# A change to a kernel

A Trainium2 kernel in raw Bass. Each change is traced through the code before it is run; then its result is given, and at the end why.

## The inputs

From the reference program:

~~~python
D_MODEL = 1024
BATCH = 1
SEQ = 1024
DEPTH = 2
DEC_BATCH = 1
DEC_SEQ = 512
PAST_LEN = 128
GRID_W = 64
NA_HEADS = 8
NA_HEAD_DIM = 64
NA_WIN_ROWS = 8
NA_WIN_COLS = 16
NA_W = NA_HEADS * NA_HEAD_DIM
CONV_CH = 512
CONV_WIDTH = 31
MLA_HEADS = 8
MLA_NOPE = 64
MLA_ROPE = 32
MLA_V = 64
Q_LORA = 256
KV_LORA = 128
ROPE_THETA = 10000.0
ATTN_BLOCK = 128
MLA_W = MLA_HEADS * MLA_V
FNET_GROUPS = 4
FNET_GROUP_DIM = 128
FNET_W = FNET_GROUPS * FNET_GROUP_DIM
PLE_DIM = 256
EPS = 1e-6
N_EVEN = (DEPTH + 1) // 2
N_ODD = DEPTH // 2
EVEN_SPLITS = (NA_W, NA_W, NA_W, NA_W, CONV_CH, CONV_CH, CONV_CH)
ODD_SPLITS = (Q_LORA, KV_LORA, MLA_ROPE, MLA_W, FNET_W, FNET_W)
EVEN_IN = sum(EVEN_SPLITS)
ODD_IN = sum(ODD_SPLITS)
kernel_name = "hybrid_natten_conformer_mla_fnet_encoder"
_drawn_inputs = setup_inputs
def setup_inputs(seed: int = 0) -> dict:
    key = jax.random.key(seed)
    ks = jax.random.split(key, 24)
    f32 = jnp.float32
    def nrm(k, shape, fan_in):
        return jax.random.normal(k, shape, f32) * (fan_in ** -0.5)
    def gain(k, shape):
        return 1.0 + 0.02 * jax.random.normal(k, shape, f32)
    return {
        "x_prompt": jax.random.normal(ks[0], (BATCH, SEQ, D_MODEL), f32),
        "x_sample": jax.random.normal(ks[1], (DEC_BATCH, DEC_SEQ, D_MODEL), f32),
        "p_prompt": jax.random.normal(ks[2], (DEPTH, BATCH, SEQ, PLE_DIM), f32),
        "p_sample": jax.random.normal(ks[3], (DEPTH, DEC_BATCH, DEC_SEQ, PLE_DIM), f32),
        "g_pre": gain(ks[4], (DEPTH, D_MODEL)),
        "g_post": gain(ks[5], (DEPTH, D_MODEL)),
        "w_ple": nrm(ks[6], (DEPTH, PLE_DIM, D_MODEL), PLE_DIM),
        "w_ple_gate": nrm(ks[7], (DEPTH, D_MODEL, D_MODEL), D_MODEL),
        "w_in_e": nrm(ks[8], (N_EVEN, D_MODEL, EVEN_IN), D_MODEL),
        "rpb": 0.1 * jax.random.normal(ks[9], (N_EVEN, NA_HEADS, 2 * NA_WIN_ROWS - 1, 2 * NA_WIN_COLS - 1), f32),
        "dw_w": nrm(ks[10], (N_EVEN, CONV_WIDTH, CONV_CH), CONV_WIDTH),
        "dw_b": 0.02 * jax.random.normal(ks[11], (N_EVEN, CONV_CH), f32),
        "cln_g": gain(ks[12], (N_EVEN, CONV_CH)),
        "cln_b": 0.02 * jax.random.normal(ks[13], (N_EVEN, CONV_CH), f32),
        "w_out_e": nrm(ks[14], (N_EVEN, NA_W + CONV_CH, D_MODEL), NA_W + CONV_CH),
        "w_in_o": nrm(ks[15], (N_ODD, D_MODEL, ODD_IN), D_MODEL),
        "q_norm_g": gain(ks[16], (N_ODD, Q_LORA)),
        "kv_norm_g": gain(ks[17], (N_ODD, KV_LORA)),
        "w_uq": nrm(ks[18], (N_ODD, Q_LORA, MLA_HEADS * (MLA_NOPE + MLA_ROPE)), Q_LORA),
        "w_ukv": nrm(ks[19], (N_ODD, KV_LORA, MLA_HEADS * (MLA_NOPE + MLA_V)), KV_LORA),
        "w_out_o": nrm(ks[20], (N_ODD, MLA_W + FNET_W, D_MODEL), MLA_W + FNET_W),
    }
def setup_inputs(seed=0):
    import zlib
    import numpy as np
    out = dict(_drawn_inputs(seed))
    spreads = {}
    factors = {'g_post': 2.951,
     'rpb': 3.265,
     'cln_g': 3.467,
     'cln_b': 3.714,
     'q_norm_g': 8.0,
     'kv_norm_g': 8.0}
    for name, (base, spread) in spreads.items():
        noise = np.random.default_rng([zlib.crc32(name.encode()), seed]).standard_normal(out[name].shape)
        drawn = base * np.exp(spread * noise) if base else spread * noise
        out[name] = __import__('jax').numpy.asarray(drawn.astype(out[name].dtype))
    for name, factor in factors.items():
        out[name] = (out[name] * factor).astype(out[name].dtype)
    return out
~~~

## The kernel

This version passes the check below. Parts that the changes do not touch are left out, as marked.

~~~python
import math
from contextlib import ExitStack
import concourse.bass as bass
from concourse import mybir
import numpy as np
F32 = mybir.dt.float32
F32R = mybir.dt.float32r
ALU = mybir.AluOpType
ACT = mybir.ActivationFunctionType
AX = mybir.AxisListType
P = 128
D = 1024
SEQS = (1024, 512)
TOK = sum(SEQS)
NT = TOK // P
NB = TOK // 512
KC = D // P
HALF = 512
HEADS = 8
DH = 64
# ... lines 21 to 23 left out
TAPS = 31
# ... lines 25 to 28 left out
QCOLS = PAIRCOLS // 4
# ... lines 30 to 35 left out
PIDX = {n: i for i, n in enumerate(PAIRS)}
QBASE = [4 * i for i in range(len(PAIRS) + 1)]
THREE = ((0, 0), (0, 1), (1, 0))
class Ctx:
# ... lines 40 to 49 left out
    def end(self):
# ... lines 51 to 54 left out
    def sem(self, name):
        s = self.nc.alloc_semaphore(name=name)
        self.sems.append(s)
        return s
# ... lines 59 to 81 left out
    def region(self, start):
        return Region(self.nc, start)
    def sb(self, name, shape, dt=F32):
        return self.stack.enter_context(self.nc.sbuf_tensor(name, shape, dt))
# ... lines 86 to 90 left out
class Region:
    def __init__(self, nc, start):
        self.nc, self.at = nc, start
    def sb(self, name, shape, dt=F32):
        off = -(-self.at // 32) * 32
        self.at = off + 4 * math.prod(shape[1:])
        return self.nc.alloc_sbuf_tensor_at(name, list(shape), dt, offset=off)
def tiles_of(ap, t):
    return ap[t * P:(t + 1) * P, :]
def load_quarter(g, sp, n):
    pair = max(i for i in range(len(PAIRS)) if QBASE[i] <= n)
    off = (n - QBASE[pair]) * QCOLS
# ... lines 103 to 106 left out
def split_quarter(g, pool, n):
    pair = max(i for i in range(len(PAIRS)) if QBASE[i] <= n)
    off = (n - QBASE[pair]) * QCOLS
    hi = g.W[0][:, pair % 2, off:off + QCOLS]
    lo = g.W[1][:, pair % 2, off:off + QCOLS]
# ... lines 112 to 116 left out
def high_quarter(g, act, n):
    pair = max(i for i in range(len(PAIRS)) if QBASE[i] <= n)
    off = (n - QBASE[pair]) * QCOLS
    act.wait_ge(g.raw_loaded[n % 2], 16 * (n // 2 + 1))
    act.copy(g.W[0][:, pair % 2, off:off + QCOLS], g.raw[:, n % 2, :]).then_inc(g.w_hi, 1)
def low_quarter(g, pool, n):
    pair = max(i for i in range(len(PAIRS)) if QBASE[i] <= n)
    off = (n - QBASE[pair]) * QCOLS
# ... lines 125 to 167 left out
def in_even(g, na, os):
    nc = g.nc
    names = ["u0", "u1", "q", "v", "k", "ga", "gb"]
    sb = g.region(g.after_rows).sb
# ... lines 172 to 198 left out
    ps = st.enter_context(nc.psum_tensor("ie_ps", [P, 6, HALF], F32))
# ... lines 200 to 376 left out
    def _(act):
# ... lines 378 to 400 left out
        for u, kd in enumerate(kinds):
# ... lines 402 to 425 left out
            else:
# ... lines 427 to 429 left out
                dst = stage_hi[:, s % 4].bitcast(F32) if kd == "v" else stage_hi[:, s % 4]
                act.activation(by_tile(n, dst), from_rows(n, ps[:, u % 6]), ACT.Copy, scale=SCALE[n]).then_inc(ev_act, 1)
    @g.cur.vector
    def _(dve):
# ... lines 434 to 468 left out
        def conv_step(cc, s):
            base = (TAPS + 1) * cc + s
# ... lines 471 to 484 left out
        def low_unit(u):
# ... lines 486 to 489 left out
            dst, src = by_tile(n, stage[:, sl]), from_rows(n, ps[:, u % 6])
# ... lines 491 to 564 left out
NG = NT // 2
# ... lines 566 to 615 left out
NA_QPOS = [4 * b + cb for b, cb in NA_TILE]
# ... lines 617 to 631 left out
        sem = lambda n: g.sem("na_" + n)
# ... lines 633 to 664 left out
def natten(g, even, rows, os):
    nc = g.nc
    with ExitStack() as st:
        region = g.region(g.base)
        sb = lambda name, shape, dt=F32: region.sb("na_" + name, shape, dt)
# ... lines 670 to 678 left out
        S = sb("s", [P, 3, 384])
# ... lines 680 to 684 left out
        ps_s = st.enter_context(nc.psum_tensor("na_ps_s", [P, 2, HALF], F32))
# ... lines 686 to 688 left out
        sem = lambda n: g.sem("na_" + n)
# ... lines 690 to 696 left out
        hi, lo, weighed, copied, back, inverted, normed = [sem(n) for n in ("hi", "lo", "weighed", "copied", "back", "inverted", "normed")]
# ... lines 698 to 785 left out
        def _(pe):
            def scores(j):
# ... lines 788 to 797 left out
                dst = ps_s[:, j % 2, 0:P * n].rearrange("p (r k) -> p r k", k=P)
# ... lines 799 to 856 left out
        def _(act):
# ... lines 858 to 868 left out
            def copy(u):
                act.wait_ge(weighed, u + 1)
                if u >= 2:
                    act.wait_ge(back, u - 1)
                act.copy(pv_sb[:, u % 2], ps_pv[:, 0:256]).then_inc(copied, 1)
# ... lines 874 to 882 left out
        def _(dve):
# ... lines 884 to 895 left out
            def low(u):
# ... lines 897 to 899 left out
                dve.tensor_tensor(at(1), ps_t[:, u % 2, :, 0:n], at(0).bitcast(F32), ALU.subtract).then_inc(lo, 1)
            def norm(u):
# ... lines 902 to 911 left out
                t0, t1 = NA_QPOS[2 * i], NA_QPOS[2 * i + 1]
                dve.tensor_tensor(out[:, hp % 2, t0:t1 + 1:t1 - t0, h % 2 * DH:h % 2 * DH + DH],
                                  ps_back[:, 0:P].rearrange("p (a d) -> p a d", a=2),
                                  rinv[:, u % 2].rearrange("p (a o) -> p a o", o=1).broadcast_to([P, 2, DH]),
                                  ALU.mult).then_inc(normed, 1)
# ... lines 917 to 924 left out
        g.end()
def rows_turned(pe, src, dst, ident, n):
    for k in range(n):
        tr = pe.transpose(dst[:, k * P:(k + 1) * P], src[:, k * P:(k + 1) * P], ident)
    return tr
class OutRows:
    def __init__(self, g, l):
        self.g, self.l = g, l
        region = g.region(OP_ROWS)
        self.inb = region.sb(f"op{l}_in", [P, 2, 4, HALF])
        self.end = region.at
        before = len(g.sems)
        sem = lambda n: g.sem(f"op{l}_{n}")
        self.rows_in = [sem("rows_in0"), sem("rows_in1")]
        self.side_in = [sem(f"side_in{i}") for i in range(4)]
        self.hi, self.lo = sem("hi"), sem("lo")
        self.sems = g.sems[before:]
        self.first = g.region(g.base + 4 * HALF).sb(f"op{l}_first", [P, 2, TOK]) if l else None
# ... lines 943 to 946 left out
    def load_side(self, sp, t):
        if self.l:
            dst, src = self.side(t).rearrange("p (c t) -> p c t", c=4), self.g.dmix[:, :, t * P:(t + 1) * P].rearrange("c p t -> p c t")
        else:
            dst, src = self.side(t), tiles_of(self.g.gate_b, t)
        sp.dma_start(dst, src).then_inc(self.side_in[t % 4], 16)
# ... lines 953 to 965 left out
    def first_high(self, act):
        act.wait_ge(self.side_in[0], 32)
        for a in range(2):
            act.copy(self.g.XT[0][:, 2 * a:2 * a + 2, 0:HALF], self.block(a)).then_inc(self.hi, 2)
    def first_low(self, dve):
        for a in range(2):
            dve.wait_ge(self.hi, 2 * a + 2)
            dve.tensor_tensor(self.g.XT[1][:, 2 * a:2 * a + 2, 0:HALF], self.block(a),
                              self.g.XT[0][:, 2 * a:2 * a + 2, 0:HALF].bitcast(F32), ALU.subtract).then_inc(self.lo, 2)
class Ple:
# ... lines 976 to 987 left out
        sem = lambda n: g.sem(pre + n)
# ... lines 989 to 998 left out
    def split_weights(self, pool, c):
        hi, lo = self.w[c]
# ... lines 1001 to 1003 left out
        pool.tensor_tensor(lo[:], self.w_raw[:], hi[:].bitcast(F32), ALU.subtract).then_inc(self.w_split, 1)
    def split_rows(self, pool, u):
        hi, lo = [x[:, u % 2] for x in self.p]
# ... lines 1007 to 1011 left out
        pool.tensor_tensor(lo, self.p_raw[:, u % 2], hi.bitcast(F32), ALU.subtract).then_inc(self.p_split, 1)
# ... lines 1013 to 1015 left out
def out_proj(g, l, rows, ple):
# ... lines 1017 to 1019 left out
    with ExitStack() as st:
        inb, rows_in, side_in, hi, lo = rows.inb, rows.rows_in, rows.side_in, rows.hi, rows.lo
        mix = g.region(rows.end).sb(pre + "mix", [P, 2, HALF])
        region = g.region(rows.end + 8 * D)
        sb = lambda name, shape, dt=F32: region.sb(pre + name, shape, dt)
# ... lines 1025 to 1028 left out
        ps = st.enter_context(nc.psum_tensor(pre + "ps", [P, 8, HALF], F32))
        sem = lambda n: g.sem(pre + n)
# ... lines 1031 to 1107 left out
        def _(pool):
            def mix_a(t):
# ... lines 1110 to 1113 left out
                pool.tensor_tensor(mix[:, s], inb[:, s, 0], inb[:, s, 1], ALU.mult).then_inc(mixed, 1)
# ... lines 1115 to 1132 left out
        def _(act):
            def half_hi(kind, t):
# ... lines 1135 to 1141 left out
                act.copy(g.XT[0][:, k0:k0 + 4, t * P:(t + 1) * P], src.rearrange("p (k c) -> p k c", c=P)).then_inc(hi, 1)
            def split_hi(t):
                act.wait_ge(turned, TURNS + t + 1)
                act.copy(g.XT[0][:, :, t * P:(t + 1) * P], full_at(t).rearrange("p (k c) -> p k c", c=P)).then_inc(hi, 1)
            def evict(t):
# ... lines 1147 to 1150 left out
                act.copy(ost[:, t % 2], src).then_inc(staged, 1)
# ... lines 1152 to 1172 left out
        def _(dve):
            def half_lo(kind, t):
# ... lines 1175 to 1178 left out
                dve.tensor_tensor(at(1), src.rearrange("p (k c) -> p k c", c=P), at(0).bitcast(F32), ALU.subtract).then_inc(lo, 1)
            def split_lo(t):
                at = lambda part: g.XT[part][:, :, t * P:(t + 1) * P]
                dve.wait_ge(hi, 2 * NT + t + 1)
                dve.tensor_tensor(at(1), full_at(t).rearrange("p (k c) -> p k c", c=P), at(0).bitcast(F32), ALU.subtract).then_inc(lo, 1)
# ... lines 1184 to 1187 left out
            for step in range(NT + 2):
                if step < NT:
# ... lines 1190 to 1197 left out
                    dve.scalar_tensor_tensor(x1[:, HALF:D], product_at(NT + t), r, gpost[:, HALF:D], ALU.mult, ALU.mult).then_inc(x1_rows, 1)
                    dve.scalar_tensor_tensor(x1[:, 0:HALF], orl[:, s], r, gpost[:, 0:HALF], ALU.mult, ALU.mult).then_inc(x1_rows, 1)
# ... lines 1200 to 1261 left out
        g.end()
def gate(g, l, ple, od, os, spent):
    nc = g.nc
    pre = f"gt{l}_"
    dst = g.x2 if l == 0 else g.y
    with ExitStack() as st:
        region = g.region(OP_ROWS)
        sb = lambda name, shape, dt=F32: region.sb(pre + name, shape, dt)
# ... lines 1270 to 1277 left out
        ps = st.enter_context(nc.psum_tensor(pre + "ps", [P, 2, HALF], F32))
        ps_t = st.enter_context(nc.psum_tensor(pre + "ps_t", [P, 2, D], F32))
        sem = lambda n: g.sem(pre + n)
# ... lines 1281 to 1288 left out
        def copy_h(act, t):
            act.wait_ge(turned, t + 1)
            act.copy(od.rows[:, :, t * P:(t + 1) * P], ps_t[:, t % 2].rearrange("p (k c) -> p k c", c=P)).then_inc(copied, 1)
# ... lines 1292 to 1298 left out
        def _(sp):
# ... lines 1300 to 1319 left out
            for u in range(U):
# ... lines 1321 to 1336 left out
                sp.dma_start(tiles_of(dst, t)[:, c * HALF:(c + 1) * HALF], x2[:, u % 3]).then_inc(stored[u % 3], 16)
# ... lines 1338 to 1374 left out
        def _(act):
            for done in g.x1_out:
                act.wait_ge(*done)
            for u in range(U + 3):
                if u < U:
# ... lines 1380 to 1384 left out
                    act.activation(th[:, u % 2], ps[:, u % 2], ACT.Tanh, scale=0.5).then_inc(tanhed, 1)
# ... lines 1386 to 1400 left out
        def _(dve):
            def h_row(t):
# ... lines 1403 to 1409 left out
                dve.scalar_tensor_tensor(h[:, t % 2, 0:HALF], h[:, t % 2, 0:HALF], r, gpre[:, 0:HALF], ALU.mult, ALU.mult).then_inc(h_rows, 1)
                dve.scalar_tensor_tensor(h[:, t % 2, HALF:D], x2[:, u % 3], r, gpre[:, HALF:D], ALU.mult, ALU.mult).then_inc(h_rows, 1)
            for u in range(U + 3):
                if u < U:
# ... lines 1414 to 1421 left out
                    dve.scalar_tensor_tensor(x2[:, s], th[:, u % 2], 1.0, ps_p[:, u % 2], ALU.add, ALU.mult).then_inc(x2_rows, 1)
                    dve.wait_ge(x2_rows, 2 * u + 1)
                    dve.scalar_tensor_tensor(x2[:, s], x2[:, s], 0.5, x1[:, s], ALU.mult, ALU.add).then_inc(x2_rows, 1)
# ... lines 1425 to 1458 left out
        g.end()
# ... lines 1460 to 1467 left out
HTOK = HT * P
# ... lines 1469 to 1473 left out
class Latents:
    def __init__(self, g):
        self.L = [g.region(g.base + 30720 * i).sb(f"la_{n}_part", [P, 3, TOK], F32R) for i, n in enumerate(("hi", "lo"))]
        self.kr = g.region(g.base + 151552).sb("la_kr", [P, 3, P])
        self.done = g.sem("la_done")
class OddRows:
    def __init__(self, g):
        self.g = g
        at = lambda off, name, *shape, dt=F32: g.region(g.base + off).sb("io_" + name, [P, *shape], dt)
# ... lines 1483 to 1485 left out
        self.S = {"S2": at(73728, "s2", 4, HTOK), "S4": at(86016, "s4", 4, HTOK), "S3": at(98304, "s3", 4, HTOK)}
# ... lines 1487 to 1492 left out
        sem = lambda n: g.nc.alloc_semaphore(name="io_" + n)
        self.hi, self.lo, self.mm = sem("hi"), sem("lo"), sem("mm")
# ... lines 1495 to 1512 left out
    def high(self, act, e):
        if self.slot_used(e):
            act.wait_ge(self.mm, self.slot_used(e))
        act.copy(self.part(0, e), self.source(e)).then_inc(self.hi, 1)
    def low(self, dve, e):
        dve.wait_ge(self.hi, e + 1)
        dve.tensor_tensor(self.part(1, e), self.source(e), self.part(0, e).bitcast(F32), ALU.subtract).then_inc(self.lo, 1)
# ... lines 1520 to 1527 left out
class OddSums:
# ... lines 1529 to 1540 left out
    def first_sums(self, pool, s):
        b11, b12, b21, b22 = [self.g.raw_tiles[:, i] for i in range(4)]
        pool.wait_ge(self.raw_in, 32 * (s + 1))
        pool.tensor_tensor(b22, b22, b12, ALU.subtract).then_inc(self.summed, 1)
        pool.wait_ge(self.summed, 4 * s + 1)
        pool.tensor_tensor(b12, b12, b11, ALU.subtract).then_inc(self.summed, 1)
    def second_sums(self, pool, s):
# ... lines 1548 to 1551 left out
        pool.tensor_tensor(b21, b21, b11, ALU.subtract).then_inc(self.summed, 1)
    def store(self, sp, s):
        group, k = divmod(s, 4)
        sp.wait_ge(self.summed, 4 * (s + 1))
        dst = self.g.odd_sums[group, :, :, k * HALF:(k + 1) * HALF].rearrange("t p c -> p t c")
        sp.dma_start(dst, self.g.raw_tiles[:]).then_inc(self.stored, 16)
# ... lines 1558 to 1560 left out
def in_odd(g, od):
# ... lines 1562 to 1567 left out
    ps = st.enter_context(nc.psum_tensor("io_ps", [P, 6, HALF], F32))
    ps_t = st.enter_context(nc.psum_tensor("io_ps_t", [P, 2, HALF], F32))
    junk = ps_t[:, 0]
    sem = lambda n: g.sem("io_" + n)
    copied, taken, tanhed, gated, squared, pooled, latent_ops = (
        sem("copied"), sem("taken"), sem("tanhed"), sem("gated"), sem("squared"), sem("pooled"), sem("latent_ops"))
    consts_in, turned, hi, kr_copied = sem("consts_in"), sem("turned"), sem("lat_hi"), sem("kr_copied")
    sums = {n: sem("sum_" + n) for n in ("S1", "S2", "S3", "S4")}
    kr_stored, lat_in, stored = [sem(f"kr_stored{i}") for i in range(3)], [sem(f"lat_in{i}") for i in range(4)], [sem(f"stored{i}") for i in range(4)]
    lo, mm_done = la.done, od.mm
# ... lines 1578 to 1600 left out
    outs_of = lambda N: [o for o, (M, _) in enumerate(outs) if M == N]
# ... lines 1602 to 1610 left out
    def dest(o):
# ... lines 1612 to 1618 left out
        t0 = half * HTOK + 512 * chunk
        return (g.gate_d if name[2] == "2" else g.f)[c, :, t0:t0 + cols.stop - cols.start]
# ... lines 1621 to 1629 left out
    TURN_AT = {ODD_G1 + 8 * 3 + x: t for t, x in enumerate((0, 1, 2, 3, 5, 7))}
# ... lines 1631 to 1649 left out
    def _(sp):
# ... lines 1651 to 1674 left out
        sp.dma_start(rope[:], g.c_rope_k).then_inc(consts_in, 16)
        sp.dma_start(latg[:], g.lat_g).then_inc(consts_in, 16)
# ... lines 1677 to 1724 left out
    def _(act):
        def squares(o):
            t = lat_tile(o)
            for i, (a, b) in enumerate(((0, NQ), (NQ, R0))):
# ... lines 1729 to 1731 left out
                act.activation(junk[:, a:b], stage[:, o % 4, a:b], ACT.Square, scale=(b - a) ** -0.5,
                               accum_out=ss[:, t, i:i + 1]).then_inc(squared, 1)
        def tanh(o):
# ... lines 1735 to 1737 left out
            act.activation(th[:, i % 2, 0:x.shape[-1]], x, ACT.Tanh, scale=0.5).then_inc(tanhed, 1)
        def high(t):
            act.wait_ge(turned, t + 1)
            act.wait_ge(od.lo, ODD_G1 + (1 if t < HT else 5) * HT)
            for k in range(3):
                act.activation(la.L[0][:, k, t * P:(t + 1) * P], ps_t[:, t % 2, k * P:(k + 1) * P], ACT.Copy,
                               scale=latg[:, k:k + 1]).then_inc(hi, 1)
# ... lines 1745 to 1751 left out
        for N in range(ODD_UNITS + 1):
# ... lines 1753 to 1785 left out
            if unit(N)[1] == 0:
                act.wait_ge(mm_done, N + 1)
                act.copy(od.u[:, unit(N)[3]], product(N)).then_inc(copied, 1)
# ... lines 1789 to 1791 left out
    def _(dve):
        def sum_s3(j):
            dve.wait_ge(g.h_copied[0], HT + j + 1)
            dve.tensor_tensor(od.block("S3", j), od.block("A11", j), od.block("A21", j), ALU.subtract).then_inc(sums["S3"], 1)
        def sum_s2(j):
            dve.wait_ge(sums["S3"], j + 1)
            dve.tensor_tensor(od.block("S2", j), od.block("A22", j), od.block("S3", j), ALU.subtract).then_inc(sums["S2"], 1)
# ... lines 1799 to 1801 left out
        def sum_s4(j):
            dve.wait_ge(sums["S2"], j + 1)
            dve.tensor_tensor(od.block("S4", j), od.block("A12", j), od.block("S2", j), ALU.subtract).then_inc(sums["S4"], 1)
# ... lines 1805 to 1829 left out
        def latent(o):
            t, x = lat_tile(o), stage[:, o % 4]
            if t == 0:
                dve.wait_ge(consts_in, 32)
# ... lines 1834 to 1836 left out
            dve.tensor_tensor(tmp[:, 0], x[:, R0:R0 + ROPE], rope[:, t, 0:ROPE], ALU.mult).then_inc(latent_ops, 1)
            dve.tensor_tensor(tmp[:, 1], x[:, R0 + ROPE:R0 + 2 * ROPE], rope[:, t, ROPE:], ALU.mult).then_inc(latent_ops, 1)
            dve.wait_ge(pooled, 2 * (t + 1))
            dve.tensor_scalar(x[:, 0:NQ], x[:, 0:NQ], ss[:, t, 0:1], None, ALU.mult).then_inc(latent_ops, 1)
            dve.tensor_scalar(x[:, NQ:R0], x[:, NQ:R0], ss[:, t, 1:2], None, ALU.mult).then_inc(latent_ops, 1)
            dve.wait_ge(latent_ops, LAT * t + 2)
            dve.tensor_tensor(x[:, R0 + DH:LATS], tmp[:, 0], tmp[:, 1], ALU.add).then_inc(latent_ops, 1)
        def low(t):
            at = lambda part, k: la.L[part][:, k, t * P:(t + 1) * P]
            dve.wait_ge(hi, 3 * (t + 1))
            for k in range(3):
                dve.scalar_tensor_tensor(at(1, k), ps_t[:, t % 2, k * P:(k + 1) * P], latg[:, k:k + 1], at(0, k).bitcast(F32),
                                         ALU.mult, ALU.subtract).then_inc(lo, 1)
# ... lines 1850 to 1852 left out
        for N in range(ODD_UNITS + 2):
# ... lines 1854 to 1860 left out
            if N >= 1:
                for o in outs_of(N - 1) if N - 1 < ODD_UNITS else ():
                    if is_gate(o):
                        i, x = gate_number(o), at_stage(o)
                        dve.wait_ge(tanhed, i + 1)
                        dve.scalar_tensor_tensor(x, th[:, i % 2, 0:x.shape[-1]], 1.0, x, ALU.add, ALU.mult).then_inc(gated, 1)
# ... lines 1867 to 1881 left out
    def _(pe):
# ... lines 1883 to 1902 left out
        for N in range(ODD_UNITS):
            group, i, x, cols = unit(N)
            B = 7 * group + i
            slot, off = PIDX[f"o7_{B // 2}"] % 2, B % 2 * 2 * QCOLS
            w = lambda part, lo, n: g.W[part][:, slot, off + lo:off + lo + n]
# ... lines 1908 to 1929 left out
class Operands:
    LOADS, PREPS = 48, 6
    def __init__(self, g):
        region = g.region(g.base)
        sb = lambda name, shape, dt=F32: region.sb("ml_" + name, shape, dt)
# ... lines 1935 to 1941 left out
        self.end = region.at
# ... lines 1943 to 1949 left out
    def prep(self, g, pool, h, s):
# ... lines 1951 to 1956 left out
        pool.tensor_tensor(self.Q[1][:, s], self.xq[:], self.Q[0][:, s].bitcast(F32), ALU.subtract).then_inc(self.prepped, 1)
        pool.tensor_tensor(self.K[1][:, s], self.xk[:], self.K[0][:, s].bitcast(F32), ALU.subtract).then_inc(self.prepped, 1)
        pool.tensor_tensor(self.V[:, s, :, DH:P], self.xv[:], self.V[:, s, :, 0:DH].bitcast(F32), ALU.subtract).then_inc(self.prepped, 1)
def latent_fnet(g, la, ml):
    nc = g.nc
    st = ExitStack()
    at = g.region(ml.end).sb
    NS = 5
    stage = [at(f"la_stage{i}", [P, TOK]) for i in range(NS)]
    qscale = g.region(g.base + 52224).sb("la_qscale", [P, TOK])
# ... lines 1967 to 1979 stand in the diff
    ps_y = st.enter_context(nc.psum_tensor("fn_ps_y", [P, 2, HALF], F32))
    ps_yh = st.enter_context(nc.psum_tensor("fn_ps_yh", [P, HALF], F32))
    ps_half = st.enter_context(nc.psum_tensor("fn_ps_half", [P, HALF], F32))
    ps = st.enter_context(nc.psum_tensor("la_ps", [P, 4, HALF], F32))
    ps_a, ps_b = ps[:, 0:2], ps[:, 2:4]
    L = la.L
# ... lines 1986 to 1993 stand in the diff
    NGR, NB_TILES = 4, NT // NB
    FOLDS, ROUNDS = 9, NT // 4
    SEQ = [(0, SEQS[0]), (SEQS[0], SEQS[1])]
    g.fnet_half = (half_copied, 2 * NGR)
    g.fnet_mm = (b_mm, 2 * NGR)
    g.fnet_out = [(s, 32 * NGR // 2) for s in out]
# ... lines 2000 to 2011 left out
    def _(sp):
        def load(c):
            if c >= 2:
                sp.wait_ge(folded, FOLDS * (c - 1))
            sp.dma_start(f[:, c % 2], g.f[c]).then_inc(f_in[c % 2], 16)
        def load_gate(c):
            if c >= 2:
                sp.wait_ge(out[c % 2], 32 * (c // 2))
            sp.dma_start(gd[:, c % 2], g.gate_d[c]).then_inc(gd_in[c % 2], 16)
# ... lines 2021 to 2024 left out
        sp.dma_start(dft_ch[:], g.c_dft_ch).then_inc(consts_in, 16)
# ... lines 2026 to 2028 left out
        for i, (kind, n) in enumerate(groups):
            evacuated(sp, 3 * i + 2)
            src = stage[i % NS][:]
            if kind == "v":
                dst = g.vv[3 * n * P:(3 * n + 3) * P, :].rearrange("(t p) c -> p t c", p=P)
                src = src.rearrange("p (t c) -> p t c", c=HALF)
            elif kind == "k":
                dst = g.kn[2 * n:2 * n + 2].rearrange("h d t -> (h d) t")
            else:
                dst = g.qs[n]
            sp.dma_start(dst, src).then_inc(stored[i % NS], 16)
            if i in (4, 8):
                load(i // 4 + 1)
            if i in (2, 3):
# ... lines 2043 to 2049 stand in the diff
        load_gate(0)
        load_gate(1)
        ml.load_rope(g, sp)
        ml.load(g, sp, 0, slice(0, DH))
        for c in range(NGR):
            for i, (t0, n) in enumerate(SEQ):
                sp.wait_ge(mixed, 2 * c + i + 1)
                sp.dma_start(g.dmix[c, :, t0:t0 + n], gd[:, c % 2, t0:t0 + n]).then_inc(out[c % 2], 16)
            if c + 2 < NGR:
# ... lines 2059 to 2069 left out
    def _(dve):
        def fold(c):
            x = f[:, c % 2]
            dve.wait_ge(f_in[c % 2], 16 * (c // 2 + 1))
            if c == 0:
                dve.memset(EO[:, :, 1, 0:513:512], 0.0).then_inc(odd_zero, 1)
            dve.tensor_copy(EO[:, c, 0, 0:513:512], x[:, 0:1025:1024]).then_inc(folded, 1)
            dve.tensor_copy(mid[:, c], x[:, 512:1281:768]).then_inc(folded, 1)
            for t0, n in SEQ:
                for i, op in enumerate((ALU.add, ALU.subtract)):
                    dve.tensor_tensor(EO[:, c, i, t0 // 2 + 1:t0 // 2 + n // 2], x[:, t0 + 1:t0 + n // 2],
                                      x[:, t0 + n - 1:t0 + n // 2:-1], op).then_inc(folded, 1)
            for i, (t0, n) in enumerate(SEQ):
                dve.tensor_reduce(fsum[:, c, i], x[:, t0:t0 + n].rearrange("p (s two) -> p two s", two=2), AX.X, ALU.add).then_inc(folded, 1)
            dve.wait_ge(folded, FOLDS * c + FOLDS - 1)
            dve.tensor_tensor(falt[:, c], fsum[:, c, :, 0], fsum[:, c, :, 1], ALU.subtract).then_inc(folded, 1)
        def low(c, r):
            i = ROUNDS * c + r
            part = lambda x: Y[x][c % 2][:, 2 * r:2 * r + 2]
# ... lines 2089 to 2094 stand in the diff
            dve.wait_ge(a_copied, w + 1)
            dve.wait_ge(b_mm, w + 1)
            if i == 0 and c:
                dve.wait_ge(mixed, 2 * c)
            dve.tensor_tensor(S[:, t0:t0 + m], a_sb[:, w % 2, 0:m], ps_b[:, w % 2, 0:m], ALU.add).then_inc(unfolded, 1)
            dve.tensor_tensor(S[:, t0 + m + 1:t0 + n], a_sb[:, w % 2, m - 1:0:-1], ps_b[:, w % 2, m - 1:0:-1],
                              ALU.subtract).then_inc(unfolded, 1)
        def mix(c, i):
            t0, n = SEQ[i]
            dve.wait_ge(gd_in[c % 2], 16 * (c // 2 + 1))
            dve.wait_ge(unfolded, 4 * c + 2 * i + 2)
            dve.wait_ge(half_copied, 2 * c + i + 1)
            dve.tensor_tensor(gd[:, c % 2, t0:t0 + n], S[:, t0:t0 + n], gd[:, c % 2, t0:t0 + n], ALU.mult).then_inc(mixed, 1)
        dve.wait_ge(g.cleared, 1)
        dve.wait_ge(scale_in, 16)
        for i, (kind, n) in enumerate(groups):
# ... lines 2111 to 2115 left out
            if kind == "q":
                if i >= NS:
                    dve.wait_ge(stored[i % NS], 16 * (i // NS))
                for j in range(3):
                    u = 3 * i + j
                    cols = slice(j * 512, (j + 1) * 512)
                    dve.wait_ge(mm_done, u + 1)
# ... lines 2123 to 2128 stand in the diff
                    mix(c - 1, 0)
# ... lines 2130 to 2137 stand in the diff
    def _(act):
        def high(c, r):
            i = ROUNDS * c + r
            act.wait_ge(y_mm, i + c + 1)
            if r == 0 and c >= 2:
                act.wait_ge(b_mm, 2 * (c - 1))
            act.copy(Y[0][c % 2][:, 2 * r:2 * r + 2], ps_y[:, i % 2].rearrange("p (c e k) -> p c e k", c=2, e=2)).then_inc(y_hi, 1)
        def half_rows(c):
            act.wait_ge(y_mm, (ROUNDS + 1) * (c + 1))
# ... lines 2147 to 2153 stand in the diff
            if w == 0:
                act.wait_ge(stored[NS - 1], 16 * len(range(NS - 1, NG_UP, NS)))
            act.wait_ge(a_mm, w + 1)
            if w >= 2:
                act.wait_ge(unfolded, 2 * (w - 1))
            act.copy(a_sb[:, w % 2, 0:m], ps_a[:, w % 2, 0:m]).then_inc(a_copied, 1)
# ... lines 2160 to 2162 left out
            act.activation(S[:, t0 + m:t0 + m + 1], ps_half[:, i:i + 1], ACT.Copy, scale=0.5 * (n * P) ** -0.5).then_inc(half_copied, 1)
        act.wait_ge(g.cleared, 1)
        act.wait_ge(*g.in_odd_mm)
        for i, (kind, n) in enumerate(groups):
# ... lines 2167 to 2171 left out
            if kind != "q":
                if i >= NS:
                    act.wait_ge(stored[i % NS], 16 * (i // NS))
                for j in range(3):
                    u = 3 * i + j
                    act.wait_ge(mm_done, u + 1)
                    act.activation(stage[i % NS][:, j * 512:(j + 1) * 512], ps[:, u % 4], ACT.Copy,
                                   scale=0.5 if kind == "v" else 1.0).then_inc(by_act, 1)
# ... lines 2180 to 2185 stand in the diff
                    if r == 2:
                        middle(c, 0)
                    high(c + 1, r)
                middle(c, 1)
                half_rows(c + 1)
# ... lines 2191 to 2194 left out
    def _(pe):
        def channels(c, r):
            if r == 0:
                pe.wait_ge(folded, FOLDS * (c + 1))
            i = ROUNDS * c + r
            if i >= 2:
                pe.wait_ge(y_lo, i - 1)
            for j in range(2):
                for e in range(2):
                    mm = pe.matmul(ps_y[:, i % 2, (2 * j + e) * P:(2 * j + e + 1) * P],
                                   EO[:, c, e, (2 * r + j) * P:(2 * r + j + 1) * P], dft_ch[:, e * P:(e + 1) * P],
                                   start=True, stop=True)
# ... lines 2207 to 2213 stand in the diff
        def tokens(c, i, e):
            t0, n = SEQ[i]
            w, m = 2 * c + i, n // 2
            nk = m // P
            if i == 0:
# ... lines 2219 to 2221 left out
            k0 = t0 // 2 // P
            dst, done = ((ps_a, a_mm), (ps_b, b_mm))[e]
            if w >= 2:
                if e == 0:
                    pe.wait_ge(a_copied, w - 1)
                else:
                    pe.wait_ge(unfolded, 2 * (w - 1))
# ... lines 2229 to 2235 stand in the diff
                                   start=e == 1 and k + a + b == 0, stop=k == nk - 1 and a == 1)
            mm.then_inc(done, 1)
        pe.wait_ge(g.cleared, 1)
        wait_pair(g, pe, "up")
        for i, (kind, n) in enumerate(groups):
            if i == FIRST:
                pe.wait_ge(*g.in_odd_taken)
                pe.wait_ge(odd_zero, 1)
                pe.wait_ge(consts_in, 16)
# ... lines 2245 to 2248 left out
            for j in range(3):
# ... lines 2250 to 2264 left out
                        terms.append((w_at(g, "up", a, 2048 + n * P, P), L[m][:, 2, cols]))
                    else:
                        terms += [(w_at(g, "up", a, k * 1024 + n * P, P), L[m][:, k, cols]) for k in range(2)]
                for x, (lhs, rhs) in enumerate(terms):
                    mm = pe.matmul(ps[:, u % 4], lhs, rhs, start=x == 0, stop=x == len(terms) - 1)
# ... lines 2270 to 2283 stand in the diff
            tokens(c, 0, 0)
            if more:
                channels(c + 1, 2)
            tokens(c, 1, 0)
            tokens(c, 0, 1)
# ... lines 2289 to 2294 left out
def mla(g, ml, bl, wb):
    nc = g.nc
    with ExitStack() as st:
        region = g.region(ml.end)
        sb = lambda name, shape, dt=F32: region.sb("mla_" + name, shape, dt)
        S = sb("s", [P, 2, 2 * HALF])
# ... lines 2301 to 2305 left out
        ps_s = st.enter_context(nc.psum_tensor("mla_ps_s", [P, 2, 2 * HALF], F32))
# ... lines 2307 to 2314 left out
        W_HIGH = {NT * h + (LAST_STEPS if h == HEADS - 1 else STEPS)[i]: p for h, c in CHUNKS.items() for i, p in enumerate(c)}
# ... lines 2316 to 2348 left out
        def _(pool):
# ... lines 2350 to 2352 left out
            for h in range(1, HEADS):
# ... lines 2354 to 2357 left out
                for i, p in enumerate(CHUNKS.get(h, [])):
# ... lines 2359 to 2409 left out
        def _(act):
            pl.give(act, "copied", "exped")
            def exp(h, j):
                pl.wait(act, "minned", h * NT + (j + 1))
                w = KEYS[j % NT][1] * P
                act.activation(S[:, j % 2, 0:w], ps_s[:, j % 2, 0:w], ACT.Exp, bias=mins[:, j % 3:j % 3 + 1], scale=-1.0,
                               accum_out=sums[:, j % NT // 2, j % 2:j % 2 + 1]).then_inc(pl["exped"], 1)
            def hi(h, j):
# ... lines 2418 to 2422 left out
                for b in range(ML_BATCHES[j % NT]):
                    q = bat(j) + b
                    pl.wait(act, "turned", h * nb + (q + 1))
                    act.copy(PT[0][:, j // 2 % 2, 4 * b:4 * b + 4, j % 2 * P:(j % 2 + 1) * P],
# ... lines 2427 to 2442 left out
        def _(dve):
# ... lines 2444 to 2447 left out
            def lo(h, j):
                for b in range(ML_BATCHES[j % NT]):
# ... lines 2450 to 2452 left out
                    dve.tensor_tensor(at(1), ps_t[:, q % 2].rearrange("p (c k) -> p c k", k=P), at(0).bitcast(F32),
                                      ALU.subtract).then_inc(pl["lo"], 1)
            def body(h, steps, live):
                for step in steps:
                    if live(step):
                        minimum(h, step)
                    if step % 2 == 0 and live(step - 8):
                        q = (step - 8) // 2
                        dst = out[:, 2 * (q % NG):2 * (q % NG) + 2, bass.ds(h * DH + q // NG * DH, DH)]
                        dve_invert(dve, h * NG, q)
                        dve_norm(dve, h * NG, q, dst)
# ... lines 2464 to 2470 left out
        g.end()
# ... lines 2472 to 2475 left out
NU = 7 * HT
RING, AHEAD = 6, 5
X1_STEP = [32, 33, 34, 36, 37, 38, 42, 43, 44, 46, 47, 48]
class Blocks:
    def __init__(self, g):
        self.g = g
        self.ring = g.region(g.base).sb("bl_ring", [P, RING, 2, 4, P], F32R)
        at = lambda off, name, *shape, dt=F32: g.region(g.base + off).sb("bl_" + name, [P, *shape], dt)
# ... lines 2484 to 2492 left out
        self.w = [[at(off + 4096 * i, f"w_ple{c}{i}", 2 * HALF, dt=F32R) for i in range(2)] for c, off in enumerate((140288, 113664))]
        self.p = [at(148480 + 2048 * i, f"p{i}", 2, PLE, dt=F32R) for i in range(2)]
        sem = lambda n: g.sem("bl_" + n)
        self.side_in, self.main_copied, self.copied = [sem("side_in0"), sem("side_in1")], sem("main_copied"), sem("copied")
        self.hi, self.lo, self.mm = sem("hi"), sem("lo"), sem("mm")
# ... lines 2498 to 2531 left out
    def high(self, act, N):
# ... lines 2533 to 2535 left out
        act.copy(self.part(0, N), self.source(N)).then_inc(self.hi, 1)
    def low(self, dve, N):
        dve.wait_ge(self.hi, N + 1)
        dve.tensor_tensor(self.part(1, N), self.source(N), self.part(0, N).bitcast(F32), ALU.subtract).then_inc(self.lo, 1)
    def sum_s3(self, eng, m, j):
        eng.wait_ge(self.lo, self.entry(m, "A11", j) + 1)
        self.wait_rows(eng, m, 1, 0, j)
        eng.tensor_tensor(self.row(0, 0, j), self.row(0, 0, j), self.row(1, 0, j), ALU.subtract).then_inc(self.sums["S3"], 1)
    def sum_s2(self, eng, m, j):
# ... lines 2545 to 2548 left out
        eng.tensor_tensor(self.s2(m, j), self.row(1, 1, j), self.row(0, 0, j), ALU.subtract).then_inc(self.sums["S2"], 1)
# ... lines 2550 to 2553 left out
    def sum_s4(self, eng, m, j):
        eng.wait_ge(self.lo, self.entry(m, "A12", j) + 1)
        eng.wait_ge(self.sums["S2"], HT * m + j + 1)
        eng.tensor_tensor(self.row(0, 1, j), self.row(0, 1, j), self.s2(m, j), ALU.subtract).then_inc(self.sums["S4"], 1)
class WeightBlocks:
# ... lines 2559 to 2562 left out
        sem = lambda n: g.sem("wb_" + n)
        self.raw_in, self.summed, self.hi, self.lo = sem("raw_in"), sem("summed"), sem("hi"), sem("lo")
        self.hi_stored, self.lo_stored = [sem(f"hi_stored{i}") for i in range(4)], sem("lo_stored")
        self.loaded = [sem(f"loaded{i}") for i in range(14)]
    def area(self, name, q, rounded=False):
        i = self.AREA[name]
        off = (i % 2 * 2 + q) * QCOLS
        return (self.g.W if rounded else self.g.W_flat)[i // 4][:, i % 4 // 2, off:off + QCOLS]
# ... lines 2571 to 2583 left out
    def sum(self, pool, m):
        pool.wait_ge(self.raw_in, 8 * 16 * (m + 1))
        for q in range(2):
            at = lambda name: self.area(name, q)
            n = 8 * m + 4 * q
            pool.tensor_tensor(at("T3"), at("B22"), at("B12"), ALU.subtract).then_inc(self.summed, 1)
            pool.tensor_tensor(at("T1"), at("B12"), at("B11"), ALU.subtract).then_inc(self.summed, 1)
# ... lines 2591 to 2593 left out
            pool.tensor_tensor(at("T4"), at("B21"), at("T2"), ALU.subtract).then_inc(self.summed, 1)
    def high(self, act, p):
# ... lines 2596 to 2600 left out
        act.copy(self.stage(p), self.area(name, q)).then_inc(self.hi, 1)
    def low(self, pool, p):
        m, b, q, name = self.piece(p)
        pool.wait_ge(self.hi, p + 1)
        pool.tensor_tensor(self.area(name, q, True), self.area(name, q), self.stage(p).bitcast(F32), ALU.subtract).then_inc(self.lo, 1)
# ... lines 2606 to 2616 left out
    def at(self, w, part, k=None):
        slot, half = divmod(w % 4, 2)
        off = 2 * half * QCOLS
        return self.g.W[part][:, slot, off:off + 2 * QCOLS] if k is None else self.g.W[part][:, slot, off + k * HALF:off + (k + 1) * HALF]
# ... lines 2621 to 2625 left out
def out_and_gate(g, bl, wb):
# ... lines 2627 to 2629 left out
    with ExitStack() as st:
        ps_e = st.enter_context(nc.psum_tensor("og_ps_e", [P, 2, HALF], F32))
        ps = st.enter_context(nc.psum_tensor("og_ps", [P, 4, HALF], F32))
        ps_t = st.enter_context(nc.psum_tensor("og_ps_t", [P, 2, HALF], F32))
        turned_at = lambda t: (ps_t if t >= HT or t % 2 else ps_e)[:].rearrange("p a c -> p (a c)")
        sem = lambda n: g.sem("og_" + n)
# ... lines 2636 to 2656 left out
        x1_at = {s: t for t, s in enumerate(X1_STEP)}
# ... lines 2658 to 2734 left out
        def _(pool):
            zero = lambda n: g.zero[:, 0:1].broadcast_to([P, n])
            def split_weights(c):
# ... lines 2738 to 2741 left out
                pool.tensor_tensor(lo[:], bl.w_raw[c][:], hi[:].bitcast(F32), ALU.subtract).then_inc(w_split, 1)
            def embedding_low(e):
                hi, lo = [x[:, e % 2] for x in bl.p]
                pool.wait_ge(p_hi, e + 1)
                pool.tensor_tensor(lo, bl.p_raw[:, e % 2], hi.bitcast(F32), ALU.subtract).then_inc(p_lo, 1)
            for t in range(NT):
# ... lines 2748 to 2751 left out
                pool.tensor_tensor(bl.mix[:, t % 2], g.attn_rows[:, t], bl.gate_rows[:, t % 2], ALU.mult).then_inc(mixed, 1)
# ... lines 2753 to 2768 left out
        def _(act):
            def main_copy(t):
                act.wait_ge(main_turned, t + 1)
                act.copy(bl.raw[:, :, 1, t * P:(t + 1) * P], wide(ps_t[:, t % 2])).then_inc(bl.main_copied, 1)
            def copy_rows(t):
                act.wait_ge(turned, t + 1)
                act.copy(bl.raw[:, :, :, t * P:(t + 1) * P].rearrange("p k e c -> p e k c"),
# ... lines 2776 to 2782 left out
            def tanh(e):
# ... lines 2784 to 2786 left out
                act.activation(bl.th[:, e % 2], bl.G[:, e % 2], ACT.Tanh, scale=0.5).then_inc(tanhed, 1)
            def embedding_high(e):
# ... lines 2789 to 2791 left out
                act.copy(bl.p[0][:, e % 2], bl.p_raw[:, e % 2]).then_inc(p_hi, 1)
            for N in range(N_ALL + 1):
# ... lines 2794 to 2802 left out
                if N < HT or NU <= N < NU + HT or NU + 2 * HT <= N < NU + 3 * HT:
# ... lines 2804 to 2806 left out
                    dst = bl.u[:, N] if N < HT else bl.o11[:, N - NU] if N < NU + HT else saved(N - NU - 2 * HT)
                    act.copy(dst, ps[:, N % 4]).then_inc(u_copied, 1)
# ... lines 2809 to 2815 left out
        def _(dve):
# ... lines 2817 to 2846 left out
            def x1_row(t):
# ... lines 2848 to 2852 left out
                dve.scalar_tensor_tensor(left, left, r, wide(bl.gpost[:, 0:HALF]), ALU.mult, ALU.mult).then_inc(x1_rows, 1)
                dve.scalar_tensor_tensor(right, right, r, wide(bl.gpost[:, HALF:D]), ALU.mult, ALU.mult).then_inc(x1_rows, 1)
# ... lines 2855 to 2882 left out
            def row(e):
# ... lines 2884 to 2890 left out
                dve.scalar_tensor_tensor(x2, bl.th[:, e % 2], 1.0, ps_e[:, e % 2], ALU.add, ALU.mult).then_inc(x2_rows, 1)
                dve.wait_ge(x2_rows, 2 * e + 1)
                dve.scalar_tensor_tensor(x2, x2, 0.5, bl.x1[:, s], ALU.mult, ALU.add).then_inc(x2_rows, 1)
# ... lines 2894 to 2981 left out
        g.end()
def build(nc, io, phases=99):
    with ExitStack() as stack:
# ... lines 2985 to 2988 left out
        g.c_ident, g.c_fold, g.c_rowm, g.c_rope_k, g.c_qscale, g.c_dft_ch, g.c_alt = (
            io["c_" + n] for n in ("ident", "fold", "rowm", "rope_k", "qscale", "dft_ch", "alt"))
# ... lines 2991 to 3007 left out
        g.base = w_at.at
        g.after_rows = g.base + ROWS_BYTES
        region = g.region(g.base)
# ... lines 3011 to 3033 left out
def lay_out(inputs):
# ... lines 3035 to 3068 left out
    alt = (1.0 - 2.0 * (np.arange(HALF) % 2))[None]
# ... lines 3070 to 3098 left out
    arrays = {
# ... lines 3100 to 3107 left out
        "c_rope_k": rope_k, "c_qscale": qscale, "c_dft_ch": dft_ch, "c_alt": alt,
# ... lines 3109 to 3120 left out
~~~

## The check

Each version is built for the chip and then run in the instruction-level simulator with its race detector on. The run must end, and the outputs must be finite and agree with the reference within bounds. A version can fail by a data race, a semaphore race, a deadlock, NaN or inf, wrong values, a read of memory that it has not written, or a refusal by the build. The simulator fills memory that was never written with NaN and refuses most reads of bytes that still belong to an earlier tile.

## Change 1, to the kernel above

~~~diff
--- before.py
+++ after.py
@@ -1967,13 +1967,14 @@
     at = g.region(g.base + 114048).sb
     f, EO = at("fn_f", [P, 2, TOK]), at("fn_eo", [P, 4, 2, TOK // 2])
     end = g.base + 150912
-    yh = g.region(end).sb("fn_y_half", [1, 2, P])
+    yh = [g.region(off).sb("fn_y_half_" + n, [1, 2, P], F32R) for n, off in (("hi", end), ("lo", g.base + 114048 + 4096))]
     dft_ch = g.region(end + 1536).sb("fn_dft_ch", [P, 2 * P])
     at = g.region(end + 2560).sb
     falt, fsum, mid = at("fn_falt", [P, 4, 2]), at("fn_alternating", [P, 4, 2, 2]), at("fn_mid", [P, 4, 2])
     at = g.region(ml.end + 12288).sb
     gd, a_sb = at("fn_gate", [P, 2, TOK]), at("fn_a", [P, 2, HALF])
-    alt = g.region(g.base + 114048).sb("fn_alt", [1, HALF])
+    alt_raw = g.region(g.base + 114048).sb("fn_alt_raw", [1, HALF])
+    alt = g.region(g.base + 114048 + 2048).sb("fn_alt", [1, HALF], F32R)
     halves = lambda ap: ap.rearrange("p (r e k) -> p r e k", e=2, k=P)
     Y = [[halves(ml.Q[i][:, 1]) for i in range(2)], [halves(ml.K[1 - i][:, 1]) for i in range(2)]]
     S = g.region(ml.end - 4 * TOK).sb("fn_s", [P, TOK])
@@ -1986,8 +1987,9 @@
     sem = lambda n: g.sem("la_" + n)
     scale_in, mm_done, by_act, by_dve, stored = sem("scale_in"), sem("mm"), sem("by_act"), sem("by_dve"), [sem(f"stored{i}") for i in range(NS)]
     sem = lambda n: g.sem("fn_" + n)
-    consts_in, alt_in, f_in, gd_in = sem("consts_in"), sem("alt_in"), [sem("f_in0"), sem("f_in1")], [sem("gd_in0"), sem("gd_in1")]
-    odd_zero, folded, y_mm, y_hi, y_lo, yh_done = sem("odd_zero"), sem("folded"), sem("y_mm"), sem("y_hi"), sem("y_lo"), sem("yh_done")
+    consts_in, alt_in, alt_ready, f_in, gd_in = sem("consts_in"), sem("alt_in"), sem("alt_ready"), [sem("f_in0"), sem("f_in1")], [sem("gd_in0"), sem("gd_in1")]
+    odd_zero, folded, y_mm, y_hi, y_lo = sem("odd_zero"), sem("folded"), sem("y_mm"), sem("y_hi"), sem("y_lo")
+    yh_hi, yh_lo = sem("yh_hi"), sem("yh_lo")
     a_mm, b_mm, half_mm, a_copied, half_copied, unfolded = (
         sem("a_mm"), sem("b_mm"), sem("half_mm"), sem("a_copied"), sem("half_copied"), sem("unfolded"))
     mixed, out = sem("mixed"), [sem("out0"), sem("out1")]
@@ -2043,7 +2045,7 @@
                 load_quarter(g, sp, quarters("dft")[i])
             if i == 12:
                 sp.wait_ge(folded, 3 * FOLDS)
-                sp.dma_start(alt[:], g.c_alt).then_inc(alt_in, 16)
+                sp.dma_start(alt_raw[:], g.c_alt).then_inc(alt_in, 16)
         sp.wait_ge(mm_done, 3 * NG_UP)
         for i in range(NS):
             sp.wait_ge(stored[i], 16 * len(range(i, NG_UP, NS)))
@@ -2089,6 +2091,11 @@
             dve.wait_ge(y_hi, i + 1)
             dve.tensor_tensor(part(1), ps_y[:, i % 2].rearrange("p (c e k) -> p c e k", c=2, e=2), part(0).bitcast(F32),
                               ALU.subtract).then_inc(y_lo, 1)
+        def half_rows_low(c):
+            dve.wait_ge(yh_hi, 2 * (c + 1))
+            for i, (t0, n) in enumerate(SEQ):
+                dve.scalar_tensor_tensor(yh[1][:, i], ps_yh[0:1, i * P:(i + 1) * P], 0.5 * (n * P) ** -0.5, yh[0][:, i].bitcast(F32),
+                                         ALU.mult, ALU.subtract).then_inc(yh_lo, 1)
         def unfold(c, i):
             t0, n = SEQ[i]
             w, m = 2 * c + i, n // 2
@@ -2123,6 +2130,7 @@
                     dve.tensor_tensor(stage[i % NS][:, cols], ps[:, u % 4], qscale[:, cols], ALU.mult).then_inc(by_dve, 1)
             if i in (3, 6, 10, 14):
                 fold(i // 4)
+        half_rows_low(0)
         for c in range(NGR):
             for r in range(ROUNDS):
                 if r == 2 and c:
@@ -2130,8 +2138,10 @@
                     mix(c - 1, 1)
                 if c + 1 < NGR:
                     low(c + 1, r)
-            for i in range(2):
-                unfold(c, i)
+            unfold(c, 0)
+            if c + 1 < NGR:
+                half_rows_low(c + 1)
+            unfold(c, 1)
         mix(NGR - 1, 0)
         mix(NGR - 1, 1)
     @g.cur.scalar
@@ -2147,7 +2157,7 @@
             if c:
                 act.wait_ge(a_mm, 2 * c)
             for i, (t0, n) in enumerate(SEQ):
-                act.activation(yh[:, i], ps_yh[0:1, i * P:(i + 1) * P], ACT.Copy, scale=0.5 * (n * P) ** -0.5).then_inc(yh_done, 1)
+                act.activation(yh[0][:, i], ps_yh[0:1, i * P:(i + 1) * P], ACT.Copy, scale=0.5 * (n * P) ** -0.5).then_inc(yh_hi, 1)
         def middle(c, i):
             t0, n = SEQ[i]
             w, m = 2 * c + i, n // 2
@@ -2180,6 +2190,8 @@
             for x in {4: (0, 1), 7: (2,), 8: (3,)}.get(i, ()):
                 high_quarter(g, act, quarters("dft")[x])
         half_rows(0)
+        act.wait_ge(alt_in, 16)
+        act.copy(alt[:], alt_raw[:]).then_inc(alt_ready, 1)
         for c in range(NGR):
             if c + 1 < NGR:
                 for r in range(ROUNDS):
@@ -2207,7 +2219,7 @@
             mm.then_inc(y_mm, 1)
         def half_channels(c):
             if c:
-                pe.wait_ge(yh_done, 2 * c)
+                pe.wait_ge(yh_lo, 2 * c)
             for i in range(2):
                 mm = pe.matmul(ps_yh[0:1, i * P:(i + 1) * P], mid[:, c, i:i + 1], dft_ch[:, 0:P], start=True, stop=True)
             mm.then_inc(y_mm, 1)
@@ -2229,7 +2241,8 @@
             else:
                 evacuated(pe, 3 * NG_UP - 4 + 2 * e + w)
             if e == 0:
-                pe.matmul(dst[:, w % 2, 0:m], yh[:, i], alt[:, 0:m], start=True, stop=False)
+                for part in range(2):
+                    pe.matmul(dst[:, w % 2, 0:m], yh[part][:, i], alt[:, 0:m], start=part == 0, stop=False)
             for k in range(nk):
                 for a, b in THREE:
                     mm = pe.matmul(dst[:, w % 2, 0:m], Y[a][c % 2][:, k0 + k, e], table(b, k),
@@ -2270,14 +2283,14 @@
                 mm.then_inc(mm_done, 1)
         half_channels(0)
         wait_pair(g, pe, "dft")
-        pe.wait_ge(alt_in, 16)
+        pe.wait_ge(alt_ready, 1)
         for c in range(NGR):
             more = c + 1 < NGR
             if more:
                 channels(c + 1, 0)
                 channels(c + 1, 1)
             pe.wait_ge(y_lo, ROUNDS * (c + 1))
-            pe.wait_ge(yh_done, 2 * (c + 1))
+            pe.wait_ge(yh_lo, 2 * (c + 1))
             if c:
                 pe.wait_ge(half_copied, 2 * c)
             pe.matmul(ps_half[:, 0:2], dft_ch[:, 0:P], falt[:, c], start=True, stop=True).then_inc(half_mm, 1)
~~~

### Trace

1. Hunks in order.
   - Layout: `yh` becomes two F32R tensors [1,2,128], hi at `end` = base+150912 and lo at base+118144. `alt_raw` (F32) is at base+114048 and `alt` (F32R) at base+116096.
   - Semaphores: `alt_ready`, `yh_hi`, `yh_lo` are new; `yh_done` goes.
   - SP: the constant's DMA now targets `alt_raw`.
   - DVE: new `half_rows_low(c)` reads `ps_yh` and yh hi, and writes yh lo. It is called before the c loop and between `unfold(c, 0)` and `unfold(c, 1)`.
   - ACT: `half_rows` writes `yh[0]` and increments `yh_hi`; a copy `alt_raw` to `alt` follows `half_rows(0)`.
   - PE: three waits are renamed, and `tokens` issues two K=1 matmuls where it had one.

2. Bytes. `f` is [P,2,1536] fp32, so slot 0 is 114048 to 120192 and slot 1 ends at 126336 (offsets from base). `EO` takes 4*2*768*4 = 24576 bytes, to 150912, which equals `end`. The new tensors are `alt_raw` 114048–116096, `alt` 116096–118144 and yh lo 118144–119168. They are disjoint and all inside f slot 0. yh hi keeps the old yh bytes 150912–151936, and `dft_ch` starts at 152448. The offsets differ by multiples of 32, so the rounding in `Region.sb` cannot make them overlap.

3. Is f slot 0 dead when the three tensors are written? Slot 0 serves c = 0 and 2; `load(2)` is issued at i=4, `fold(2)` runs at i=10, and `fold(3)` uses slot 1.
   - `alt_raw`: SP does `sp.wait_ge(folded, 3 * FOLDS)` = 27, which covers all of `fold(2)`.
   - `alt`: ACT does `act.wait_ge(alt_in, 16)`. That DMA was issued after folded 27, so the order carries over.
   - yh lo: DVE writes it after its own `fold(2)`. Program order alone would not be enough to close this, but `fold(2)` contains `dve.wait_ge(folded, FOLDS * c + FOLDS - 1)` = 26. That wait covers every instruction reading `x`; the 27th reads only `fsum`. The wait closes it.

4. `alt` chain. DMA, then `alt_in` 16, then the ACT copy, then `alt_ready` 1, then `pe.wait_ge(alt_ready, 1)` before the c loop. PE has no other reader of `alt`, and nothing printed rewrites it. The values are ±1, exact under any rounding to F32R, so no low part of `alt` is needed.

5. yh chain at c=0. ACT waits y_mm 4 (ROUNDS = 12//4 = 3, plus one `half_channels`). Its two activations bring `yh_hi` to 2. DVE waits `2 * (c + 1)` = 2 and its two instructions bring `yh_lo` to 2; PE waits 2. For c=1 the values are y_mm 8, yh_hi 4, yh_lo 4, and for c=3 y_mm 16, 8, 8. The counts agree. DVE executes c = 0, then c+1 = 1, 2, 3: four calls, 8 increments.

6. Overwrites of yh. `half_rows(c)` for c≥1 waits `a_mm` 2c, so both `tokens(c-1, i, 0)` have finished reading yh hi. Could DVE still be reading yh hi for c-1? PE waited `yh_lo` 2c before those tokens, so DVE's reads ended earlier. `half_rows_low(c)` writes yh lo after `yh_hi` 2(c+1), whose ACT increments came after `a_mm` 2c. PE's reads of yh lo are therefore ordered by the same chain.

7. `ps_yh` bank. ACT and DVE both read it, and the Trainium skill's PSUM page says even read with read collides on one bank and quadrant. DVE waits for both `yh_hi` increments of the trip, so ACT has finished; ACT's next read needs the next `half_channels`. That one, for c≥1, does `pe.wait_ge(yh_lo, 2 * c)`, so DVE has finished before PE writes. ACT's read precedes DVE's, so it is covered too.

8. Deadlock before the loop. PE: `half_channels(0)`, `wait_pair`, then `alt_ready`. ACT: `half_rows(0)` needs only y_mm 4, then `alt_in`, which needs folded 27 from DVE's group loop. DVE: `half_rows_low(0)` after the group loop. SP's DMA at i=12 does not wait on any new semaphore. No cycle.

9. Deadlock inside the loop, c=0. PE issues `channels(1,0)` and `channels(1,1)` (i=3 needs y_lo 2, i=4 needs y_lo 3, the latter already reached by `low(0,2)`). Then come yh_lo 2, `tokens(0,0,0)`, `channels(1,2)` (y_lo 4, from `low(1,0)`), `tokens(0,1,0)`, `tokens(0,0,1)`. DVE finishes `low(1,*)`, then `unfold(0,0)` needs a_copied 1 and b_mm 1. Next, `half_rows_low(1)` needs `half_rows(1)`: a_mm 2 and y_mm 8. The call of `half_channels(1)` is in the omitted lines 2289–2294.
   Suppose it comes only after `tokens(0,1,1)`: w=1 takes the `evacuated` branch and does not need `unfold(0,1)`. ACT reaches `half_rows(1)` after `middle(0,1)`, w=1, which has no unfolded wait.

10. Middle trip, c=1. `tokens(1,1,1)` has w=3 and waits unfolded 2*(3-1) = 4, supplied by both unfolds of c=0. `middle(1,1)` waits the same 4. So `half_rows_low(2)`, standing before `unfold(1,1)`, waits on nothing that needs `unfold(1,1)`, wherever `half_channels(2)` falls in that tail. At c=2, w=5 waits unfolded 8, from c=1; the shape repeats. At c=3 there is no call, so the unfolds run straight on. ACT's `half_copied` work is in `middle`, ahead of `half_rows(c + 1)`, and its printed waits, `a_mm` w + 1 and `unfolded` 2*(w - 1), need nothing that stands behind the new wait within a trip. Within trip c, `mix(c-1, ·)` at r==2 comes before the new wait, so that wait does not delay what it supplies.

11. Arithmetic and legality. hi = rounded(scale·ps); lo = scale·ps − hi, with the same scale `0.5 * (n * P) ** -0.5`. The K=1 matmuls add (hi+lo)·alt; `start=part == 0` clears once, and later matmuls accumulate. `stop` still falls on the last THREE term, a=1.
   The DVE instruction has one PSUM tensor and one SBUF tensor, all [1,128] on partition 0, and an immediate scalar. Writing F32R from `scalar_tensor_tensor` and from `act.copy` rounds at the producer. The matmul has both operands F32R, [1,128] and [1,512] or [1,256], with output at most one bank. The Trainium skill gives no rule against a one-row contraction.

12. After the phase. Bytes 116096–119168 now live until the last `tokens`. Exported guards are `g.fnet_mm = (b_mm, 2 * NGR)`, `half_copied` and `out`; b_mm 8 follows every e=0 matmul on PE's in-order queue. The later users' waits are omitted, but `alt_raw`'s bytes below formerly lived equally long. Two more semaphores net; the total cannot be formed here.

13. The riskiest new access is yh lo placed inside f slot 0, closed by the `folded` wait inside `fold(2)`. The riskiest wait is `half_rows_low(c + 1)` between the unfolds, closed in step 10 by the unfolded thresholds lagging a trip. No fault is found; the remaining doubt is in omitted code after the phase. The forecast is a pass.

Verdict before the run: it passes the check (chance of passing: 86 in 100).

### Result

The version passed the check. It also gave the right result on a Trainium2 chip.

## Why change 1 passed

A near version failed with a data race:

~~~text
PsumBankConflict: PSUM bank conflict (core 0): DVE READ(fn_ps_yh) and the earlier Activation READ(fn_ps_yh) both use PSUM bank 2, partitions 0-31, and nothing orders them: the earlier instruction is Activation instruction #719 and engine DVE is only synchronized with Activation instructions through #718.
Prior Instruction I-13663 : ACT Activation out=[dt.float32r@fn_y_half_hi_13260_set+128:[[256, 1], [1, 128]]] in=[dt.float32@fn_ps_yh_set+128:[[512, 1], [1, 128]], 0, 0.001953125, 0] func=ActivationFunctionType.Copy  update:S[fn_yh_hi]++1
[cut]
~~~

From that version to this one:

~~~diff
--- before.py
+++ after.py
@@ -2093,6 +2093,6 @@
                               ALU.subtract).then_inc(y_lo, 1)
         def half_rows_low(c):
+            dve.wait_ge(yh_hi, 2 * (c + 1))
             for i, (t0, n) in enumerate(SEQ):
-                dve.wait_ge(yh_hi, 2 * c + i + 1)
                 dve.scalar_tensor_tensor(yh[1][:, i], ps_yh[0:1, i * P:(i + 1) * P], 0.5 * (n * P) ** -0.5, yh[0][:, i].bitcast(F32),
                                          ALU.mult, ALU.subtract).then_inc(yh_lo, 1)
~~~

The easiest place to break is bank 2 on partitions 0-31. ACT's `half_rows` and DVE's `half_rows_low` both read `ps_yh` there, each in two pieces (i = 0 and i = 1). Two reads on different engines still conflict: the message says so in "both use PSUM bank 2", and the Trainium skill's PSUM page counts reads against reads, even at disjoint columns.

The line that holds is `dve.wait_ge(yh_hi, 2 * (c + 1))` ahead of the loop: DVE starts only when both ACT copies of that trip are complete.

The near version waited `2 * c + i + 1` inside the loop. At i = 0 that is met by the first copy alone, so DVE reads columns 0-127 while ACT may still read 128-255. The message fits: the prior instruction's output is `fn_y_half_hi` at +128, its scale 0.001953125 equals 0.5·(512·128)^-0.5, so it is the i = 1 copy; DVE is synchronized "only" through #718, one short of #719. The trip is not named.

The other directions also close: `pe.wait_ge(yh_lo, 2 * c)` keeps the next `half_channels` behind DVE, and ACT's next read waits on that matmul. The near version on a chip: not run; by the skill page it would likely raise `PSUM_COLLISION` if the reads overlapped.

The trace in hindsight. Step 7 decided it: it names the bank rule for two readers and the wait for both `yh_hi` increments, which is exactly the near version's fault, though step 13 ranked other places as riskier. Recounted and agreeing: f slot 0 to 120192, FOLDS 9 with the wait at 26, `yh_hi` 2, 4 and 8, `y_mm` 4, 8 and 16, `unfolded` 4 and 8. Steps 9 and 10 rested on the left-out call of `half_channels(c + 1)`, and step 12 on left-out later waits and semaphore totals. The pass settles those for the simulator, and the chip run gave the right result.

To carry over. When a second engine is made to read a PSUM bank that another engine reads in several pieces, check that its wait covers all of the other engine's accesses to that bank and quadrant, not only the piece with the same columns.
